# A change to a kernel

A Trainium2 kernel in Tile for eight cores. Each change is traced through the code before it is run; then its result is given, and at the end why.

## The inputs

From the reference program:

~~~python
D_MODEL = 1024
BATCH = 1
SEQ = 1024
DEPTH = 1
GRID_W = 64
HG_HEADS = 4
HG_DK = 128
HG_DV = 128
HG_W = HG_HEADS * HG_DK
HG_CHUNK = 64
AT_HEADS = 8
AT_KV_HEADS = 2
AT_GROUP = AT_HEADS // AT_KV_HEADS
AT_HD = 64
AT_W = AT_HEADS * AT_HD
AT_KV_W = AT_KV_HEADS * AT_HD
Q_BLOCK = 128
ROPE_THETA = 10000.0
ROPE_AXIS_DIM = AT_HD // 2
D_FF = 2816
CONV_W = 3
EPS = 1e-6
IN_SIZES = (HG_W, HG_W, HG_W, HG_W, HG_W,
            AT_W, AT_KV_W, AT_KV_W,
            D_MODEL, D_MODEL)
D_IN = int(sum(IN_SIZES))
IN_SPLITS = tuple(int(v) for v in np.cumsum(IN_SIZES)[:-1])
kernel_name = "hybrid_hgrn2_gqa2drope_convffn_encoder"
_first_inputs = setup_float32
_narrow_inputs = setup_float32
~~~

The reference program's inputs, by name, type and shape, before any split over the cores:

~~~text
x: bfloat16 [1, 1024, 1024]
norm1_g: bfloat16 [1, 1024]
w_in: bfloat16 [1, 1024, 5376]
hg_lb_fwd: bfloat16 [2, 512]
hg_lb_bwd: bfloat16 [2, 512]
hg_onorm_g: bfloat16 [1, 128]
q_norm_g: bfloat16 [1, 64]
k_norm_g: bfloat16 [1, 64]
w_branch_a: bfloat16 [1, 512, 1024]
w_branch_b: bfloat16 [1, 512, 1024]
w_out: bfloat16 [1, 1024, 1024]
norm2_g: bfloat16 [1, 1024]
w_up: bfloat16 [1, 1024, 5632]
conv_w: bfloat16 [1, 3, 5632]
conv_b: bfloat16 [1, 5632]
w_down: bfloat16 [1, 2816, 1024]
~~~

## The kernel

This version passes the check below.

~~~python
from contextlib import ExitStack
import ml_dtypes
import numpy as np
import concourse.bass as bass
from concourse import mybir
BF = mybir.dt.bfloat16
FH = mybir.dt.float16
F32 = mybir.dt.float32
U8 = mybir.dt.uint8
AF = mybir.ActivationFunctionType
OP = mybir.AluOpType
AX = mybir.AxisListType
EPS = 1e-6
GROUPS = [list(range(8))]
def input_shard_spec():
    return {}
def _tables():
    bf = ml_dtypes.bfloat16
    eye = np.eye(128, dtype=np.float32)
    perm = np.stack([eye, eye[::-1]]).astype(bf)
    pos = np.arange(1024)
    inv = 10000.0 ** (-np.arange(0, 32, 2, dtype=np.float32) / 32.0)
    trig = []
    for d in range(2):
        t = pos if d == 0 else 1023 - pos
        cols = []
        for p in (t // 64, t % 64):
            ang = p.astype(np.float32)[:, None] * inv[None, :]
            cols.append((np.cos(ang), np.sin(ang)))
        cos = np.concatenate([cols[0][0], cols[0][0], cols[1][0], cols[1][0]], axis=1)
        sin = np.concatenate([-cols[0][1], cols[0][1], -cols[1][1], cols[1][1]], axis=1)
        cs = np.stack([cos, sin], axis=1)
        trig.append(cs.reshape(8, 128, 128).transpose(1, 0, 2).reshape(128, 1024))
    trig = np.stack(trig).astype(np.float16)
    hm = np.ones((8, 130), np.float32)
    hm[0, 0] = 0
    hm[7, 129] = 0
    core = np.concatenate([hm, (np.arange(8) % 2)[:, None].astype(np.float32)], axis=1).astype(bf)
    p = np.arange(128)
    amask = ((p[:, None] <= p[None, :]) & (p[:, None] // 64 == p[None, :] // 64)).astype(np.uint8)
    return perm, trig, core, amask
def kernel(tc, ins, outs):
    nc = tc.nc
    out = outs[0]
    pid = nc.partition_id()
    dirv = pid % 2
    head = pid // 2
    kvh = pid // 4
    perm_np, trig_np, core_np, amask_np = _tables()
    perm_d = nc.inline_tensor(perm_np, "c_perm")
    trig_d = nc.inline_tensor(trig_np, "c_trig")
    core_d = nc.inline_tensor(core_np, "c_core")
    amask_d = nc.inline_tensor(amask_np, "c_amask")
    x = ins["x"][0]
    w_in = ins["w_in"][0]
    w_up = ins["w_up"][0]
    w_down = ins["w_down"][0]
    V, S, G, T, Y = nc.vector, nc.scalar, nc.gpsimd, nc.tensor, nc.sync
    with ExitStack() as es:
        P = es.enter_context(tc.sbuf_pool(name="P", bufs=1))
        W = es.enter_context(tc.sbuf_pool(name="W", bufs=10))
        esP = ExitStack()
        PS = esP.enter_context(tc.psum_pool(name="PS", bufs=1))
        NB = {"s1": 2, "s2": 2, "pv": 1, "b1": 2, "gx": 1}
        def bank(shape, name="pb", tag="b1"):
            return PS.tile(shape, F32, name=name, tag=tag, bufs=NB[tag])
        esA = ExitStack()
        A = esA.enter_context(tc.sbuf_pool(name="A", bufs=1))
        esX = ExitStack()
        X = esX.enter_context(tc.sbuf_pool(name="X", bufs=1))
        perm = P.tile([128, 128], BF, name="perm")
        ident = P.tile([128, 128], BF, name="ident")
        S.dma_start(out=perm[:], in_=perm_d[bass.ds(dirv, 1), :, :].rearrange("a p f -> p (a f)"))
        S.dma_start(out=ident[:], in_=perm_d[0])
        xt = [X.tile([128, 1024], BF, name="xt%d" % i) for i in range(8)]
        win = X.tile([128, 8, 576], BF, name="win")
        def xload(i):
            Y.dma_start(out=xt[i][:], in_=x[bass.ds((dirv * (7 - 2 * i) + i) * 128, 128), :])
        def wcols(dst0, off, n):
            Y.dma_start(out=win[:, :, dst0:dst0 + n],
                        in_=w_in[:, bass.ds(off, n)].rearrange("(k p) c -> p k c", p=128))
        for i in range(4):
            xload(i)
        wcols(256, 2560 + pid * 64, 64)
        wcols(320, 3072 + kvh * 64, 64)
        wcols(384, 512 + head * 128, 128)
        wcols(512, 3200 + kvh * 64, 64)
        for i in range(4, 8):
            xload(i)
        wcols(0, 1024 + dirv * 512 + head * 128, 128)
        wcols(128, head * 128, 128)
        vrow = P.tile([128, 3, 128], BF, name="vrow")
        V.memset(vrow[0:32, 0, :], 0.0)
        epsc = P.tile([128, 1], F32, name="epsc")
        V.memset(epsc[:], EPS)
        S.dma_start(out=vrow[0:8, 0, :], in_=ins["norm1_g"][0].rearrange("(r f) -> r f", f=128))
        S.preload_act_table_set("natural_log_exp_and_others")
        G.dma_start(out=vrow[16:18, 0, :], in_=ins["hg_lb_fwd"][:, bass.ds(head * 128, 128)])
        G.dma_start(out=vrow[18:20, 0, :], in_=ins["hg_lb_bwd"][:, bass.ds(head * 128, 128)])
        G.dma_start(out=vrow[20:21, 0, :], in_=ins["hg_onorm_g"][:, :])
        G.dma_start(out=vrow[8:16, 0, :], in_=ins["norm2_g"][0].rearrange("(r f) -> r f", f=128))
        gqk = P.tile([128, 2, 64], BF, name="gqk")
        G.dma_start(out=gqk[:, 0, :], in_=ins["q_norm_g"][0:1, :].to_broadcast([128, 64]))
        G.dma_start(out=gqk[:, 1, :], in_=ins["k_norm_g"][0:1, :].to_broadcast([128, 64]))
        trig = A.tile([128, 8, 2, 64], FH, name="trig")
        G.dma_start(out=trig[:], in_=trig_d[bass.ds(dirv, 1), :, :].rearrange("a p (t c d) -> p (a t) c d", t=8, c=2))
        corec = P.tile([128, 131], BF, name="corec")
        G.dma_start(out=corec[:], in_=core_d[bass.ds(pid, 1), :].to_broadcast([128, 131]))
        amask = P.tile([128, 128], U8, name="amask")
        G.dma_start(out=amask[:], in_=amask_d[:, :])
        G.dma_start(out=vrow[0:44, 1, :], in_=ins["conv_w"][0, 0].rearrange("(r f) -> r f", f=128))
        G.dma_start(out=vrow[44:88, 1, :], in_=ins["conv_w"][0, 1].rearrange("(r f) -> r f", f=128))
        G.dma_start(out=vrow[0:44, 2, :], in_=ins["conv_w"][0, 2].rearrange("(r f) -> r f", f=128))
        G.dma_start(out=vrow[44:88, 2, :], in_=ins["conv_b"][0].rearrange("(r f) -> r f", f=128))
        xo = X.tile([128, 1024], BF, name="xo")
        xh = X.tile([2, 1024], BF, name="xh")
        Y.dma_start(out=xo[:], in_=x[bass.ds(pid * 128, 128), :])
        Y.dma_start(out=xh[0:1, :], in_=x[bass.ds((pid * 128 + 1023) % 1024, 1), :])
        Y.dma_start(out=xh[1:2, :], in_=x[bass.ds((pid * 128 + 128) % 1024, 1), :])
        def wtile():
            return W.tile([128, 4096], BF, name="wt", tag="wt")
        gp = []
        for i in range(5):
            t = wtile()
            tv = t[:].rearrange("p (k c) -> p k c", k=8)
            c0 = 2048 if i == 0 else 3328 + (i - 1) * 512
            Y.dma_start(out=tv, in_=w_in[:, c0:c0 + 512].rearrange("(k p) c -> p k c", p=128))
            gp.append(tv)
        wa = wtile()[:].rearrange("p (k c) -> p k c", k=4)
        Y.dma_start(out=wa, in_=ins["w_branch_a"][0].rearrange("(k p) c -> p k c", p=128))
        wb = []
        wbv = ins["w_branch_b"][0].rearrange("(j o p) c -> o p j c", o=2, p=64)
        for o in range(2):
            t = wtile()[:].rearrange("p (k c) -> p k c", k=4)
            Y.dma_start(out=t[0:64], in_=wbv[o])
            wb.append(t)
        wo = []
        for o in range(2):
            t = wtile()[:].rearrange("p (k c) -> p k c", k=4)
            Y.dma_start(out=t, in_=ins["w_out"][0][o * 512:(o + 1) * 512, :].rearrange("(k p) c -> p k c", p=128))
            wo.append(t)
        wu, wd = [None] * 11, [None] * 6
        def load_up(i, t):
            t = t.rearrange("p (k g c) -> p k g c", k=8, g=2)
            for g in range(2):
                c0 = g * 2816 + i * 256
                Y.dma_start(out=t[:, :, g, :], in_=w_up[:, c0:c0 + 256].rearrange("(k p) c -> p k c", p=128))
            wu[i] = t
        def load_down(i, t):
            n = 4 if i < 5 else 2
            t = t.rearrange("p (k c) -> p k c", k=4)
            Y.dma_start(out=t[:, 0:n], in_=w_down[i * 512:i * 512 + n * 128, :].rearrange("(k p) c -> p k c", p=128))
            wd[i] = t
        ffn_order = []
        for i in range(6):
            ffn_order += [(load_up, 2 * i)] + ([(load_up, 2 * i + 1)] if i < 5 else []) + [(load_down, i)]
        onesm = P.tile([128, 128], BF, name="onesm")
        G.memset(onesm[:], 1.0 / 1024)
        onesh = P.tile([128, 128], BF, name="onesh")
        G.memset(onesh[:], 1.0 / 128)
        rmask = A.tile([128, 1024], BF, name="rmask")
        G.memset(rmask[:], 1.0)
        G.memset(rmask[:].rearrange("p (n c) -> p n c", c=64)[:, :, 0:1], 0.0)
        def rsqrt(dst, src, scale=1.0):
            S.activation(dst, src, AF.Ln, scale=scale, bias=epsc[:])
            S.activation(dst, dst, AF.Exp, scale=-0.5)
        uT = P.tile([128, 8, 1024], FH, name="uT", tag="uT")
        stat = A.tile([128, 16], F32, name="stat")
        permr = A.tile([128, 8, 128], FH, name="permr")
        vec = P.tile([128, 24], F32, name="vec")
        g1c, g2c, onc = vec[:, 0:8], vec[:, 8:16], vec[:, 20:21]
        corf = P.tile([128, 131], F32, name="corf")
        hmask, dflag = corf[:, 0:130], corf[:, 130:131]
        lbd = P.tile([128, 8], F32, name="lbd")
        lb, omlb, nomlb = lbd[:, 4:5], lbd[:, 5:6], lbd[:, 6:7]
        sg = A.tile([128, 1024], F32, name="sg")
        qh = A.tile([128, 1024], BF, name="qh")
        tok = A.tile([128, 8, 384], FH, name="tok")
        G.memset(tok[:, :, 320:384], 1.0)
        def sq_act(i):
            jk = A.tile([128, 1024], BF, name="jka", tag="ep")
            S.activation(jk[:], xt[i][:], AF.Square, accum_out=stat[:, i:i + 1])
        def sq_dve(i):
            jk = A.tile([128, 1024], BF, name="jkv", tag="en")
            V.scalar_tensor_tensor(out=jk[:], in0=xt[i][:], scalar=1.0, in1=xt[i][:],
                                   op0=OP.mult, op1=OP.mult, accum_out=stat[:, i:i + 1])
        def rs(i, n):
            rsqrt(stat[:, 8 + i:8 + i + n], stat[:, i:i + n], 1.0 / 1024)
            for ii in range(i, i + n):
                V.tensor_scalar(out=permr[:, ii, :], in0=perm[:], scalar1=stat[:, 8 + ii:9 + ii], scalar2=None, op0=OP.mult)
        def tr(hf):
            for k in range(8):
                pt = bank([128, 512], "tps", "s1" if k % 2 else "s2")
                for q in range(4):
                    T.matmul(pt[:, q * 128:(q + 1) * 128], lhsT=xt[hf * 4 + q][:, k * 128:(k + 1) * 128],
                             rhs=permr[:, hf * 4 + q, :], start=True, stop=True)
                dst = uT[:, k, hf * 512:(hf + 1) * 512]
                if k % 2 == 0:
                    S.activation(dst, pt[:], AF.Copy, scale=g1c[:, k:k + 1])
                else:
                    V.tensor_scalar(out=dst, in0=pt[:], scalar1=g1c[:, k:k + 1], scalar2=None, op0=OP.mult)
        def tokproj(i):
            pp = bank([128, 320], "pp")
            for k in range(8):
                T.matmul(pp[:], lhsT=uT[:, k, i * 128:(i + 1) * 128], rhs=win[:, k, 256:576], start=(k == 0), stop=(k == 7))
            S.activation(tok[:, i, 0:320], pp[:], AF.Copy)
        def proj(hf, w0, tag):
            pf = bank([128, 512], "pf", tag)
            for k in range(8):
                T.matmul(pf[:], lhsT=win[:, k, w0:w0 + 128], rhs=uT[:, k, hf * 512:(hf + 1) * 512],
                         start=(k == 0), stop=(k == 7))
            return pf
        with tc.manual_schedule(engines={mybir.EngineType.Activation, mybir.EngineType.DVE, mybir.EngineType.PE}):
            sq_act(0)
            sq_dve(1)
            sq_act(2)
            vps = bank([128, 32], "vps", "gx")
            T.matmul(vps[:, 0:32], lhsT=vrow[0:32, 0, :], rhs=ident[0:32, 0:32], start=True, stop=True)
            sq_dve(3)
            V.tensor_copy(out=vec[:], in_=vps[:, 0:24])
            rs(0, 4)
            tr(0)
            sq_act(4)
            sq_dve(5)
            tokproj(0)
            tokproj(1)
            sq_act(6)
            sq_dve(7)
            rs(4, 4)
            tokproj(2)
            V.tensor_copy(out=corf[:], in_=corec[:])
            V.tensor_sub(out=lbd[:, 0:1], in0=vec[:, 16:17], in1=vec[:, 17:18])
            V.tensor_sub(out=lbd[:, 1:2], in0=vec[:, 18:19], in1=vec[:, 19:20])
            V.tensor_sub(out=lbd[:, 2:3], in0=lbd[:, 1:2], in1=lbd[:, 0:1])
            V.scalar_tensor_tensor(out=lbd[:, 4:5], in0=lbd[:, 2:3], scalar=dflag, in1=lbd[:, 0:1], op0=OP.mult, op1=OP.add)
            V.tensor_scalar(out=lbd[:, 5:6], in0=lbd[:, 4:5], scalar1=-1.0, scalar2=None, op0=OP.mult)
            tr(1)
            tokproj(3)
        def sigmoid_exp(dst, src, tmp, scale=-1.0):
            S.activation(tmp, src, AF.Exp, scale=scale)
            S.activation(tmp, tmp, AF.Ln, bias=1.0)
            S.activation(dst, tmp, AF.Exp, scale=-1.0)
        sigmoid_exp(lbd[:, 4:6], lbd[:, 4:6], lbd[:, 0:2])
        V.tensor_scalar(out=lbd[:, 6:7], in0=lbd[:, 5:6], scalar1=-1.0, scalar2=None, op0=OP.mult)
        gl = A.tile([128, 1024], F32, name="gl", tag="gl")
        for hf in range(2):
            sl = slice(hf * 512, (hf + 1) * 512)
            pf = proj(hf, 0, "gx" if hf else "pv")
            sigmoid_exp(sg[:, sl], pf[:], gl[:, sl])
        for i in range(4, 8):
            tokproj(i)
        xT = P.tile([128, 8, 130], BF, name="xT")
        for q in range(4):
            pt = bank([128, 2, 128], "xtp", "gx")
            for j in range(2):
                k = q * 2 + j
                T.matmul(pt[:, j, :], lhsT=xo[:, k * 128:(k + 1) * 128], rhs=ident[:], start=True, stop=True)
            S.activation(xT[:, q * 2:q * 2 + 2, 1:129], pt[:], AF.Copy)
        pt = bank([128, 8, 2], "xhp", "gx")
        for k in range(8):
            T.matmul(pt[:, k, :], lhsT=xh[0:2, k * 128:(k + 1) * 128], rhs=ident[0:2, 0:2], start=True, stop=True)
        S.activation(xT[:, :, 0:130:129], pt[:], AF.Copy)
        def rms_T(pool, src, gcol, dst, mask=None, eng=V):
            sq = pool.tile([128, 8, 130], BF, name="rsq", tag="rsq")
            S.activation(sq[:], src[:], AF.Square)
            G.tensor_tensor(out=dst[:], in0=src[:], in1=gcol.unsqueeze(2).to_broadcast([128, 8, 130]), op=OP.mult)
            ps = bank([128, 130], "rps", "gx")
            for k in range(8):
                T.matmul(ps[:], lhsT=onesm[:], rhs=sq[:, k, :], start=(k == 0), stop=(k == 7))
            r = pool.tile([128, 130], F32, name="rst", tag="rst")
            rsqrt(r[:], ps[:])
            if mask is not None:
                V.tensor_tensor(out=r[:], in0=r[:], in1=mask, op=OP.mult)
            eng.tensor_tensor(out=dst[:], in0=dst[:], in1=r[:].unsqueeze(1).to_broadcast([128, 8, 130]), op=OP.mult)
        uO = P.tile([128, 8, 130], FH, name="uO")
        rms_T(X, xT, g1c, uO, eng=G)
        cg = A.tile([128, 8, 2, 64], FH, name="cg")
        sgn = A.tile([128, 8, 2, 64], FH, name="sgn")
        for c in range(2):
            G.tensor_tensor(out=cg[:, :, c, :], in0=trig[:, :, 0, :],
                            in1=gqk[:, c:c + 1, :].to_broadcast([128, 8, 64]), op=OP.mult)
            for ax in range(2):
                for hh in range(2):
                    d0 = ax * 32 + hh * 16
                    s0 = ax * 32 + (1 - hh) * 16
                    G.tensor_tensor(out=sgn[:, :, c, d0:d0 + 16], in0=trig[:, :, 1, d0:d0 + 16],
                                    in1=gqk[:, c:c + 1, s0:s0 + 16].to_broadcast([128, 8, 16]), op=OP.mult)
        qT = A.tile([65, 1024], FH, name="qT")
        kT = A.tile([65, 1024], FH, name="kT")
        G.memset(kT[64:65, :], 1.0)
        for hf in range(2):
            ts = slice(hf * 4, hf * 4 + 4)
            qk = tok[:, ts, 0:128]
            qsq = A.tile([128, 4, 128], BF, name="qsq", tag="qsq", bufs=2)
            V.tensor_tensor(out=qsq[:], in0=qk, in1=qk, op=OP.mult)
            qms = A.tile([128, 8], F32, name="qms", tag="qms", bufs=2)
            V.tensor_reduce(out=qms[:], in_=qsq[:].rearrange("p t (c d) -> p (t c) d", d=64), axis=AX.X, op=OP.add)
            rsqrt(qms[:], qms[:], 1.0 / 64)
            qm2 = qms[:].rearrange("p (t c) -> p t c", c=2)
            V.tensor_scalar(out=qm2[:, :, 0:1], in0=qm2[:, :, 0:1], scalar1=0.125, scalar2=None, op0=OP.mult)
            qn = A.tile([128, 4, 128], FH, name="qn", tag="qn", bufs=2)
            V.tensor_tensor(out=qn[:].rearrange("p t (c d) -> p t c d", d=64),
                            in0=qk.rearrange("p t (c d) -> p t c d", d=64),
                            in1=qm2.unsqueeze(3).to_broadcast([128, 4, 2, 64]), op=OP.mult)
            r1 = A.tile([128, 4, 128], FH, name="r1", tag="r1", bufs=2)
            V.tensor_tensor(out=r1[:], in0=qn[:], in1=cg[:, ts].rearrange("p t c d -> p t (c d)"), op=OP.mult)
            r2 = A.tile([128, 4, 128], FH, name="r2", tag="qsq", bufs=2)
            qn5 = qn[:].rearrange("p t (x h d) -> p (t x) h d", h=2, d=16)
            r25 = r2[:].rearrange("p t (x h d) -> p (t x) h d", h=2, d=16)
            sg5 = sgn[:, ts].rearrange("p t c (x h d) -> p (t c x) h d", h=2, d=16)
            for hh in range(2):
                V.tensor_tensor(out=r25[:, :, hh, :], in0=qn5[:, :, 1 - hh, :], in1=sg5[:, :, hh, :], op=OP.mult)
            qr = A.tile([128, 4, 128], FH, name="qr", tag="qn", bufs=2)
            V.tensor_tensor(out=qr[:], in0=r1[:], in1=r2[:], op=OP.add)
            for c, dstt in ((1, kT), (0, qT)):
                pt = bank([64, 512], "qkp", "s1" if c else "s2")
                for j in range(4):
                    T.matmul(pt[:, j * 128:(j + 1) * 128], lhsT=qr[:, j, c * 64:(c + 1) * 64], rhs=ident[:],
                             start=True, stop=True)
                S.activation(dstt[0:64, hf * 512:(hf + 1) * 512], pt[:], AF.Copy)
        S.activation(gl[:], sg[:], AF.Ln, scale=omlb, bias=lb)
        kk = A.tile([128, 1024], BF, name="kk")
        G.tensor_scalar(out=kk[:], in0=sg[:], scalar1=nomlb, scalar2=omlb, op0=OP.mult, op1=OP.add)
        bc = A.tile([128, 1024], F32, name="bc")
        V.tensor_tensor_scan(out=bc[:], data0=rmask[:], data1=gl[:], initial=0.0, op0=OP.mult, op1=OP.add)
        b3 = bc[:].rearrange("p (n c) -> p n c", c=64)
        bm = A.tile([128, 16, 64], F32, name="bm", tag="gl")
        V.tensor_tensor(out=bm[:], in0=b3, in1=b3[:, :, 31:32].to_broadcast([128, 16, 64]), op=OP.subtract)
        al = A.tile([128, 16], F32, name="al")
        V.tensor_tensor(out=al[:, 0:15].unsqueeze(2), in0=bm[:, 0:15, 63:64], in1=b3[:, 1:16, 31:32], op=OP.add)
        S.activation(al[:, 0:15], al[:, 0:15], AF.Exp)
        ep = A.tile([128, 1024], BF, name="ep", tag="ep")
        en = A.tile([128, 1024], BF, name="en", tag="en")
        bmf = bm[:].rearrange("p n c -> p (n c)")
        S.activation(en[:], bmf, AF.Exp, scale=-1.0)
        kd = A.tile([128, 1024], BF, name="kd")
        V.tensor_tensor(out=kd[:], in0=kk[:], in1=en[:], op=OP.mult)
        for hf in range(2):
            sl = slice(hf * 512, (hf + 1) * 512)
            pq = proj(hf, 128, "gx" if hf else "pv")
            sq_ = A.tile([128, 512], F32, name="sq_", tag="ep" if hf else "sq_")
            sigmoid_exp(sq_[:], pq[:], sq_[:])
            V.tensor_tensor(out=qh[:, sl], in0=pq[:], in1=sq_[:], op=OP.mult)
        S.activation(ep[:], bmf, AF.Exp)
        qd = A.tile([128, 1024], BF, name="qd")
        V.tensor_tensor(out=qd[:], in0=qh[:], in1=ep[:], op=OP.mult)
        esX.close()
        PT = esA.enter_context(tc.sbuf_pool(name="PT", bufs=1))
        nmx = PT.tile([128, 8, 2], F32, name="nmx")
        nmr = PT.tile([128, 8], F32, name="nmr")
        nmb = PT.tile([128, 8], FH, name="nmb")
        aT = PT.tile([64, 1026], BF, name="aT")
        G.memset(aT[:, 0:1026:1025], 0.0)
        rden = PT.tile([64, 1024], F32, name="rden")
        def pass1(hq):
            for i in range(hq * 4, hq * 4 + 4):
                for hf in range(2):
                    ps = bank([128, 512], "smax", "s1")
                    T.matmul(ps[:], lhsT=qT[0:64, i * 128:(i + 1) * 128],
                             rhs=kT[0:64, hf * 512:(hf + 1) * 512], start=True, stop=True)
                    V.tensor_reduce(out=nmx[:, i, hf:hf + 1], in_=ps[:], axis=AX.X, op=OP.max)
            ts = slice(hq * 4, hq * 4 + 4)
            V.tensor_reduce(out=nmr[:, ts], in_=nmx[:, ts, :], axis=AX.X, op=OP.max)
            V.tensor_scalar(out=nmb[:, ts], in0=nmr[:, ts], scalar1=-1.0, scalar2=None, op0=OP.mult)
            pm = bank([128, 512], "pm", "s2")
            for j in range(4):
                i = hq * 4 + j
                T.matmul(pm[64:65, j * 128:(j + 1) * 128], lhsT=nmb[:, i:i + 1], rhs=ident[:], start=True, stop=True)
            S.activation(qT[64:65, hq * 512:(hq + 1) * 512], pm[64:65, :], AF.Copy)
        last_exp = [None]
        def pass2(hq):
            sl = slice(hq * 512, (hq + 1) * 512)
            pv = bank([128, 512], "pv%d" % hq, "pv")
            for kt in range(8):
                ps = bank([128, 512], "sexp", "s2")
                T.matmul(ps[:], lhsT=kT[:, kt * 128:(kt + 1) * 128], rhs=qT[:, sl], start=True, stop=True)
                pe = PT.tile([128, 512], FH, name="pe", tag="pe", bufs=6)
                S.activation(pe[:], ps[:], AF.Exp)
                T.matmul(pv[:], lhsT=tok[:, kt, 256:384], rhs=pe[:], start=(kt == 0), stop=(kt == 7))
            S.activation(rden[:, sl], pv[64:128, :], AF.Ln)
            last_exp[0] = S.activation(rden[:, sl], rden[:, sl], AF.Exp, scale=-1.0).ins
            V.tensor_tensor(out=aT[:, 1 + hq * 512:1 + (hq + 1) * 512], in0=pv[0:64, :], in1=rden[:, sl], op=OP.mult)
        def hgrn_intra():
            kdT = PT.tile([128, 8, 128], BF, name="kdT")
            for q in range(2):
                pt = bank([128, 4, 128], "kdp")
                for j in range(4):
                    i = q * 4 + j
                    T.matmul(pt[:, j, :], lhsT=kd[:, i * 128:(i + 1) * 128], rhs=ident[:], start=True, stop=True)
                S.activation(kdT[:, q * 4:q * 4 + 4, :], pt[:], AF.Copy)
            asb = PT.tile([128, 8, 128], BF, name="asb")
            G.memset(asb[:], 0.0)
            for q in range(2):
                pa = bank([128, 4, 128], "pa")
                for j in range(4):
                    sl = slice((q * 4 + j) * 128, (q * 4 + j + 1) * 128)
                    T.matmul(pa[:, j, :], lhsT=kd[:, sl], rhs=qd[:, sl], start=True, stop=True)
                V.copy_predicated(out=asb[:, q * 4:q * 4 + 4, :], mask=amask[:].unsqueeze(1).to_broadcast([128, 4, 128]), data=pa[:])
            return kdT, asb
        def hgrn_state(kdT, asb):
            tn = PT.tile([128, 16, 128], BF, name="tn")
            wprev = None
            for q in range(2):
                pu = [bank([128, 4, 128], "pu%d" % o) for o in range(2)]
                for j in range(8):
                    n = q * 8 + j
                    if n < 15:
                        hp = (n % 2) * 64
                        T.matmul(pu[n % 2][:, j // 2, :], lhsT=kdT[hp:hp + 64, n // 2, :], rhs=tok[hp:hp + 64, n // 2, 128:256],
                                 start=True, stop=True)
                for j in range(8):
                    n = q * 8 + j
                    if n == 15:
                        continue
                    wst = PT.tile([128, 128], F32, name="wst", tag="wst", bufs=5)
                    if n == 0:
                        V.tensor_copy(out=wst[:], in_=pu[0][:, 0, :])
                    else:
                        V.scalar_tensor_tensor(out=wst[:], in0=wprev[:], scalar=al[:, n - 1:n], in1=pu[n % 2][:, j // 2, :],
                                               op0=OP.mult, op1=OP.add)
                    if n % 2:
                        G.tensor_scalar(out=tn[:, n + 1, :], in0=wst[:], scalar1=al[:, n:n + 1], scalar2=None, op0=OP.mult)
                    else:
                        S.activation(tn[:, n + 1, :], wst[:], AF.Copy, scale=al[:, n:n + 1])
                    wprev = wst
            oT = PT.tile([128, 1026], BF, name="oT")
            G.memset(oT[:, 0:1026:1025], 0.0)
            for hf in range(2):
                po = bank([128, 512], "po")
                for j in range(4):
                    i = hf * 4 + j
                    T.matmul(po[:, j * 128:(j + 1) * 128], lhsT=tok[:, i, 128:256], rhs=asb[:, i, :],
                             start=(j == 0), stop=False, skip_group_check=True)
                for j in range(8):
                    n = hf * 8 + j
                    if n:
                        T.matmul(po[:, j * 64:(j + 1) * 64], lhsT=tn[:, n, :], rhs=qd[:, n * 64:(n + 1) * 64],
                                 start=False, stop=(j == 7), skip_group_check=True)
                S.activation(oT[:, 1 + hf * 512:1 + (hf + 1) * 512], po[:], AF.Copy)
            return oT
        pass1(0)
        kdT, asb = hgrn_intra()
        pass2(0)
        pass1(1)
        oT = hgrn_state(kdT, asb)
        pass2(1)
        snd = P.tile([128, 8, 130], BF, name="snd")
        recv = P.tile([128, 8, 130], BF, name="recv")
        sndb = P.tile([64, 8, 130], BF, name="sndb")
        recvb = P.tile([64, 8, 130], BF, name="recvb")
        for sn, rc, src, eng in ((snd, recv, oT, G), (sndb, recvb, aT, V)):
            for i in range(8):
                slot = dirv * (7 - 2 * i) + i
                eng.tensor_copy(out=sn[:, bass.ds(slot, 1), :], in_=src[:, i * 128:i * 128 + 130].unsqueeze(1))
            with tc.collective(replica_groups=GROUPS, shared_outs=[rc[:]], sems=1) as cc:
                (rsem,) = cc.sems
                inc = cc.remote_dma_broadcast_einops(rc[:], sn[:], remote_sem=rsem, rearrange="R p S f -> S p R f")
                cc.wait_inc(rsem, inc, acquire=[rc[:]])
        vps = bank([128, 176], "vps2", "gx")
        T.matmul(vps[:, 0:88], lhsT=vrow[0:88, 1, :], rhs=ident[0:88, 0:88], start=True, stop=True)
        T.matmul(vps[:, 88:176], lhsT=vrow[0:88, 2, :], rhs=ident[0:88, 0:88], start=True, stop=True)
        cvec = P.tile([128, 176], F32, name="cvec")
        V.tensor_copy(out=cvec[:], in_=vps[:])
        cwc = [cvec[:, 0:44], cvec[:, 44:88], cvec[:, 88:132]]
        cbc = cvec[:, 132:176]
        graw = P.tile([128, 20, 130], BF, name="graw")
        gsig = P.tile([128, 20, 130], BF, name="gsig")
        og = P.tile([128, 4, 130], BF, name="og")
        for i in range(5):
            for c2 in range(2):
                pg = bank([128, 2, 130], "pg", "gx")
                for j in range(2):
                    c = c2 * 2 + j
                    for k in range(8):
                        T.matmul(pg[:, j, :], lhsT=gp[i][:, k, c * 128:(c + 1) * 128], rhs=uO[:, k, :],
                                 start=(k == 0), stop=(k == 7))
                gs = slice(i * 4 + c2 * 2, i * 4 + c2 * 2 + 2)
                S.activation(graw[:, gs, :], pg[:], AF.Copy)
        esA.close()
        esP.close()
        PS = es.enter_context(tc.psum_pool(name="PB", bufs=1))
        NB = {"b1": 5, "gx": 1, "pd": 2}
        ut2 = P.tile([128, 2, 4096], BF, name="ut2", tag="uT")
        W2 = es.enter_context(tc.sbuf_pool(name="W2", bufs=5))
        for i, (ld, a) in enumerate(ffn_order):
            if i < 2:
                ld(a, ut2[:, i, :])
            elif 7 <= i < 12:
                ld(a, W2.tile([128, 4096], BF, name="wt2", tag="wt2")[:])
            else:
                ld(a, wtile()[:])
        B = es.enter_context(tc.sbuf_pool(name="B", bufs=1))
        with tc.manual_schedule(engines={mybir.EngineType.Activation}):
            oh = B.tile([128, 4, 130], BF, name="oh")
            rv = recv[:].rearrange("p (h d) f -> p h d f", d=2)
            V.tensor_tensor(out=oh[:], in0=rv[:, :, 0, 0:130], in1=rv[:, :, 1, 129::-1], op=OP.add)
            osq = B.tile([128, 4, 130], BF, name="osq")
            S.activation(osq[:], oh[:], AF.Square)
            ors = B.tile([128, 4, 130], F32, name="ors")
            oa = B.tile([128, 4, 130], BF, name="oa")
            for q in range(2):
                ps = bank([128, 2, 130], "ops")
                T.matmul(ps[:], lhsT=onesh[:], rhs=osq[:, q * 2:q * 2 + 2, :], start=True, stop=True)
                rsqrt(ors[:, q * 2:q * 2 + 2, :], ps[:])
            S.activation(gsig[:], graw[:], AF.Sigmoid)
            S.preload_act_table_set("natural_log_exp_and_others")
            V.scalar_tensor_tensor(out=og[:], in0=graw[:, 0:4, :], scalar=onc, in1=gsig[:, 0:4, :], op0=OP.mult, op1=OP.mult)
            sga, sgb = gsig[:, 4:12, :], gsig[:, 12:20, :]
            ohg = B.tile([128, 4, 130], BF, name="ohg")
            V.tensor_tensor(out=ohg[:], in0=oh[:], in1=og[:], op=OP.mult)
            V.tensor_tensor(out=oa[:], in0=ohg[:], in1=ors[:], op=OP.mult)
            mT = B.tile([128, 8, 130], BF, name="mT")
            for c2 in range(4):
                pb_ = bank([128, 2, 130], "yb")
                for j in range(2):
                    c = c2 * 2 + j
                    for s in range(8):
                        rhs = recvb[:, s, :] if s % 2 == 0 else recvb[:, s, 129::-1]
                        T.matmul(pb_[:, j, :], lhsT=wb[s % 2][0:64, s // 2, c * 128:(c + 1) * 128], rhs=rhs,
                                 start=(s == 0), stop=(s == 7))
                pa_ = bank([128, 2, 130], "ya")
                for j in range(2):
                    c = c2 * 2 + j
                    for k in range(4):
                        T.matmul(pa_[:, j, :], lhsT=wa[:, k, c * 128:(c + 1) * 128], rhs=oa[:, k, :],
                                 start=(k == 0), stop=(k == 3))
                tb = B.tile([128, 2, 130], F32, name="tb", tag="tb", bufs=2)
                V.tensor_tensor(out=tb[:], in0=pb_[:], in1=sgb[:, c2 * 2:c2 * 2 + 2, :], op=OP.mult)
                ta = B.tile([128, 2, 130], F32, name="ta", tag="ta", bufs=2)
                V.tensor_tensor(out=ta[:], in0=pa_[:], in1=sga[:, c2 * 2:c2 * 2 + 2, :], op=OP.mult)
                V.tensor_tensor(out=mT[:, c2 * 2:c2 * 2 + 2, :], in0=ta[:], in1=tb[:], op=OP.add)
            x2 = B.tile([128, 8, 130], F32, name="x2")
            x2b = B.tile([128, 8, 128], BF, name="x2b")
            for c2 in range(4):
                ps = bank([128, 2, 130], "wo")
                for j in range(2):
                    c = c2 * 2 + j
                    for k in range(8):
                        T.matmul(ps[:, j, :], lhsT=wo[k // 4][:, k % 4, c * 128:(c + 1) * 128], rhs=mT[:, k, :],
                                 start=(k == 0), stop=(k == 7))
                V.tensor_tensor(out=x2[:, c2 * 2:c2 * 2 + 2, :], in0=ps[:], in1=xT[:, c2 * 2:c2 * 2 + 2, :], op=OP.add)
                G.tensor_copy(out=x2b[:, c2 * 2:c2 * 2 + 2, :], in_=x2[:, c2 * 2:c2 * 2 + 2, 1:129])
            hn = B.tile([128, 8, 130], FH, name="hn")
            rms_T(B, x2, g2c, hn, mask=hmask)
            S.preload_act_table_set("silu_and_others")
        hh_ = B.tile([128, 22, 128], BF, name="hh")
        def down(j, hf):
            T.matmul(pd[hf][:], lhsT=hh_[:, j, :], rhs=wd[j // 4][:, j % 4, hf * 512:(hf + 1) * 512],
                     start=False, stop=(j == 21), skip_group_check=True)
        pd = [bank([128, 512], "pd%d" % hf, "pd") for hf in range(2)]
        for hf in range(2):
            for c in range(4):
                T.matmul(pd[hf][:, c * 128:(c + 1) * 128], lhsT=x2b[:, hf * 4 + c, :], rhs=ident[:],
                         start=(c == 0), stop=False, skip_group_check=True)
        for j in range(22):
            ps = bank([128, 2, 130], "up")
            for g in range(2):
                for k in range(8):
                    T.matmul(ps[:, g, :], lhsT=wu[j // 2][:, k, g, (j % 2) * 128:(j % 2) * 128 + 128], rhs=hn[:, k, :],
                             start=(k == 0), stop=(k == 7))
            cv = []
            for g in range(2):
                ct = g * 22 + j
                c0 = B.tile([128, 128], F32, name="c0", tag="c0", bufs=4)
                S.activation(c0[:], ps[:, g, 0:128], AF.Identity, scale=cwc[0][:, ct:ct + 1], bias=cbc[:, ct:ct + 1])
                c1 = B.tile([128, 128], F32, name="c1", tag="c1", bufs=4)
                V.scalar_tensor_tensor(out=c1[:], in0=ps[:, g, 1:129], scalar=cwc[1][:, ct:ct + 1], in1=c0[:],
                                       op0=OP.mult, op1=OP.add)
                c2 = B.tile([128, 128], F32, name="c2", tag="c2", bufs=4)
                V.scalar_tensor_tensor(out=c2[:], in0=ps[:, g, 2:130], scalar=cwc[2][:, ct:ct + 1], in1=c1[:],
                                       op0=OP.mult, op1=OP.add)
                cv.append(c2)
            sl_ = B.tile([128, 128], F32, name="sl_", tag="sl_", bufs=3)
            S.activation(sl_[:], cv[1][:], AF.Silu)
            G.tensor_tensor(out=hh_[:, j, :], in0=cv[0][:], in1=sl_[:], op=OP.mult)
            down(j, 0)
        osb = B.tile([128, 2, 512], BF, name="osb")
        everyt = P.tile([128, 2, 8, 512], BF, name="every", tag="uT")
        everyh = [everyt[:, hf] for hf in range(2)]
        outv = out[0].rearrange("(r p) f -> p r f", p=128)
        for hf in range(2):
            if hf == 1:
                for j in range(22):
                    down(j, 1)
            if hf == 0:
                S.activation(osb[:, 0, :], pd[0][:], AF.Copy)
            else:
                V.tensor_copy(out=osb[:, 1, :], in_=pd[1][:])
            eh = everyh[hf]
            with tc.collective(replica_groups=GROUPS, shared_outs=[eh], sems=1) as cc:
                (rs,) = cc.sems
                inc = cc.remote_dma_broadcast_einops(eh, osb[:, hf, :], remote_sem=rs, repeat="R p f -> S p R f")
                cc.wait_inc(rs, inc, acquire=[eh])
            Y.dma_start(out=outv[:, :, hf * 512:(hf + 1) * 512], in_=eh)
~~~

## The check

Each version is built for the chip and then run in the instruction-level simulator with its race detector on. The run must end, and the outputs must be finite and agree with the reference within bounds. A version can fail by a data race, a semaphore race, a deadlock, NaN or inf, wrong values, a read of memory that it has not written, or a refusal by the build. The simulator fills memory that was never written with NaN and refuses most reads of bytes that still belong to an earlier tile. Tile gives a tile its slot at its first write; tiles of one tag take their slots in the order in which the code first writes them, while other ready work may be reordered; a deadlock over slots is found when the kernel is built.

## Change 1, to the kernel above

~~~diff
--- before.py
+++ after.py
@@ -274,6 +274,13 @@
             eng.tensor_tensor(out=dst[:], in0=dst[:], in1=r[:].unsqueeze(1).to_broadcast([128, 8, 130]), op=OP.mult)
         uO = P.tile([128, 8, 130], FH, name="uO")
         rms_T(X, xT, g1c, uO, eng=G)
+        vps = bank([128, 176], "vps2", "gx")
+        T.matmul(vps[:, 0:88], lhsT=vrow[0:88, 1, :], rhs=ident[0:88, 0:88], start=True, stop=True)
+        T.matmul(vps[:, 88:176], lhsT=vrow[0:88, 2, :], rhs=ident[0:88, 0:88], start=True, stop=True)
+        cvec = P.tile([128, 176], F32, name="cvec")
+        S.activation(cvec[:], vps[:], AF.Copy)
+        cwc = [cvec[:, 0:44], cvec[:, 44:88], cvec[:, 88:132]]
+        cbc = cvec[:, 132:176]
         cg = A.tile([128, 8, 2, 64], FH, name="cg")
         sgn = A.tile([128, 8, 2, 64], FH, name="sgn")
         for c in range(2):
@@ -343,9 +350,27 @@
             V.tensor_tensor(out=qh[:, sl], in0=pq[:], in1=sq_[:], op=OP.mult)
         S.activation(ep[:], bmf, AF.Exp)
         qd = A.tile([128, 1024], BF, name="qd")
-        V.tensor_tensor(out=qd[:], in0=qh[:], in1=ep[:], op=OP.mult)
+        G.tensor_tensor(out=qd[:], in0=qh[:], in1=ep[:], op=OP.mult)
         esX.close()
         PT = esA.enter_context(tc.sbuf_pool(name="PT", bufs=1))
+        graw = P.tile([128, 20, 130], BF, name="graw")
+        gsig = P.tile([128, 20, 130], BF, name="gsig")
+        og = P.tile([128, 4, 130], BF, name="og")
+        def gate_units():
+            for i in range(5):
+                for c2 in range(2):
+                    pg = bank([128, 2, 130], "pg", "gx")
+                    for j in range(2):
+                        c = c2 * 2 + j
+                        for k in range(8):
+                            T.matmul(pg[:, j, :], lhsT=gp[i][:, k, c * 128:(c + 1) * 128], rhs=uO[:, k, :],
+                                     start=(k == 0), stop=(k == 7))
+                    gs = slice(i * 4 + c2 * 2, i * 4 + c2 * 2 + 2)
+                    S.activation(graw[:, gs, :], pg[:], AF.Copy)
+                    yield
+        units = gate_units()
+        def fill():
+            next(units, None)
         nmx = PT.tile([128, 8, 2], F32, name="nmx")
         nmr = PT.tile([128, 8], F32, name="nmr")
         nmb = PT.tile([128, 8], FH, name="nmb")
@@ -359,6 +384,8 @@
                     T.matmul(ps[:], lhsT=qT[0:64, i * 128:(i + 1) * 128],
                              rhs=kT[0:64, hf * 512:(hf + 1) * 512], start=True, stop=True)
                     V.tensor_reduce(out=nmx[:, i, hf:hf + 1], in_=ps[:], axis=AX.X, op=OP.max)
+                if i not in (0, 1):
+                    fill()
             ts = slice(hq * 4, hq * 4 + 4)
             V.tensor_reduce(out=nmr[:, ts], in_=nmx[:, ts, :], axis=AX.X, op=OP.max)
             V.tensor_scalar(out=nmb[:, ts], in0=nmr[:, ts], scalar1=-1.0, scalar2=None, op0=OP.mult)
@@ -423,6 +450,8 @@
                     else:
                         S.activation(tn[:, n + 1, :], wst[:], AF.Copy, scale=al[:, n:n + 1])
                     wprev = wst
+                    if j % 4 == 3:
+                        fill()
             oT = PT.tile([128, 1026], BF, name="oT")
             G.memset(oT[:, 0:1026:1025], 0.0)
             for hf in range(2):
@@ -444,6 +473,8 @@
         pass1(1)
         oT = hgrn_state(kdT, asb)
         pass2(1)
+        for _ in units:
+            pass
         snd = P.tile([128, 8, 130], BF, name="snd")
         recv = P.tile([128, 8, 130], BF, name="recv")
         sndb = P.tile([64, 8, 130], BF, name="sndb")
@@ -456,26 +487,6 @@
                 (rsem,) = cc.sems
                 inc = cc.remote_dma_broadcast_einops(rc[:], sn[:], remote_sem=rsem, rearrange="R p S f -> S p R f")
                 cc.wait_inc(rsem, inc, acquire=[rc[:]])
-        vps = bank([128, 176], "vps2", "gx")
-        T.matmul(vps[:, 0:88], lhsT=vrow[0:88, 1, :], rhs=ident[0:88, 0:88], start=True, stop=True)
-        T.matmul(vps[:, 88:176], lhsT=vrow[0:88, 2, :], rhs=ident[0:88, 0:88], start=True, stop=True)
-        cvec = P.tile([128, 176], F32, name="cvec")
-        V.tensor_copy(out=cvec[:], in_=vps[:])
-        cwc = [cvec[:, 0:44], cvec[:, 44:88], cvec[:, 88:132]]
-        cbc = cvec[:, 132:176]
-        graw = P.tile([128, 20, 130], BF, name="graw")
-        gsig = P.tile([128, 20, 130], BF, name="gsig")
-        og = P.tile([128, 4, 130], BF, name="og")
-        for i in range(5):
-            for c2 in range(2):
-                pg = bank([128, 2, 130], "pg", "gx")
-                for j in range(2):
-                    c = c2 * 2 + j
-                    for k in range(8):
-                        T.matmul(pg[:, j, :], lhsT=gp[i][:, k, c * 128:(c + 1) * 128], rhs=uO[:, k, :],
-                                 start=(k == 0), stop=(k == 7))
-                gs = slice(i * 4 + c2 * 2, i * 4 + c2 * 2 + 2)
-                S.activation(graw[:, gs, :], pg[:], AF.Copy)
         esA.close()
         esP.close()
         PS = es.enter_context(tc.psum_pool(name="PB", bufs=1))
~~~

### Trace

1. Hunks in order.
 - Hunk 1: `vps2` (tag "gx"), its two matmuls and `cvec` move up to just after `rms_T(X, xT, g1c, uO, eng=G)`. The evacuation becomes `S.activation(cvec[:], vps[:], AF.Copy)`, where it was `V.tensor_copy`.
 - Hunk 2: the `qd` product moves from V to G. `graw`, `gsig` and `og` are made after `esX.close()`. The gate projection becomes the generator `gate_units`, with `fill()` as `next(units, None)`.
 - Hunk 3: `pass1` calls `fill()` for `i not in (0, 1)`.
 - Hunk 4: `hgrn_state` calls `fill()` when `j % 4 == 3`.
 - Hunk 5: `for _ in units: pass` comes after `pass2(1)`.
 - Hunk 6: the old blocks after the collectives go away.

2. `vps2` operands. `vrow[0:88, 1, :]` is filled by two DMAs, rows 0:44 from `conv_w[0, 0]` and rows 44:88 from `conv_w[0, 1]`. Plane 2 gets `conv_w[0, 2]` and `conv_b` in the same rows. All four are issued on G near the top, before the moved matmuls in code order, so Tile has the read-after-write edges. `ident[0:88, 0:88]` comes from the first DMAs on S. No row from 88 on is read. The output is 176 fp32 columns, 704 bytes, in one 2 KiB bank. The second matmul's `start=True` clears the bits of the bank; does that hurt columns 0:88? The Trainium skill's PSUM page says the bits are cleared and not the data, and nothing accumulates onto those columns later. Both matmuls are single-shot, so this closes.

3. `cvec`. ScalarE may read PSUM and write SBUF; the data are fp32 to fp32 with a Copy. The readers `cwc` and `cbc` sit in the FFN loop, far later, under the same names. The name `vps` was used before for the 32-column tile, whose only reader `V.tensor_copy(out=vec[:], in_=vps[:, 0:24])` is traced in the manual block above, so rebinding loses nothing. Copy is a filler function present in every table set, so the activation set is not disturbed.

4. Order on tag "gx", with one slot. New code order: `vps`, `pf` with hf=1, four `xtp`, `xhp`, `rps`, `vps2`, `pq` with hf=1, then ten `pg`. Does any tile need a later one on the tag before it can be released?
 - `rps` is released by the `rsqrt` read on S.
 - `vps2` is released by the `cvec` copy, which needs only DMAs made at the start.
 - `pq` with hf=1 is released by `sigmoid_exp` and the `qh` product. Its `sq_` takes tag "ep" there, after the `jka` squares and before `ep` itself; that sequence is untouched.
 - Each `pg` is released by its own `graw` copy.
 No tile waits on a successor, so there is no cycle on the slot.

5. `qd` on G. `qh`, `ep` and `qd` are bf16 tiles in pool A, all SBUF, with shape [128, 1024]. GpSimd has no PSUM access, and none is asked for. `qh` is written by V from `pq`, and `ep` by S; both come before. The readers are the `pa` and `po` matmuls. The skill's GPSIMD page warns that consecutive Pool instructions do not order the eight cores among themselves. Here both inputs come from other engines and the consumer is PE, so each dependency crosses engines and gets a wait from Tile. A neighbour on G is `G.memset(aT[:, 0:1026:1025], 0.0)`, which may take old X space and so waits for X readers. Those readers are `xt`, `win`, `xo`, `xh`, `rsq` and `rst` users, and none of them depends on `qd`. No cycle follows.

6. Counting the generator. It yields after each of 5 × 2 = 10 units.
 - `pass1(0)`: i = 0 and 1 skip, i = 2 and 3 fill, so units 0 and 1.
 - `pass1(1)`: i = 4, 5, 6, 7, so units 2 to 5.
 - `hgrn_state`, q=0: j=3 and j=7 give units 6 and 7. q=1: j=3 (n=11) gives unit 8. At j=7, n is 15 and `continue` leaves before `fill()`.
 That makes 9. Is the tenth lost? `for _ in units` resumes after the ninth yield, runs i=4, c2=1 and then ends. Slices for that last unit are `gs = slice(18, 20)`; the first is 0:2 and a middle one (i=2, c2=0) is 8:10. All 20 rows of `graw` are written before `S.activation(gsig[:], graw[:], AF.Sigmoid)`.

7. Late binding. `bank` looks up `PS` and `NB` when called. Both are rebound only after `esP.close()`, and every unit has run by then, so each `pg` lands in the old pool under tag "gx". `c`, `k`, `j` and `i` are locals of the generator and do not disturb the loops of `pass1` or `hgrn_state`. `fill` is defined before both are called.

8. Interleaved PSUM use. Bank budget: 2+2+1+2+1 = 8, unchanged. A `pg` unit between matmuls of `smax` or after `pu` writes a bank of its own. Could its `start=True` break an open group? In `hgrn_state` it is traced between chain steps that read `pu`, before `po` opens, and even if Tile moves it into an open `pv` or `po` group, the zero region is the "gx" bank alone. Within `pg`, eight matmuls of j=0 end before j=1 starts, and 2×130 fp32 is 1040 bytes. That closes.

9. Readiness of `uO` and `gp`. `uO` is written on G inside `rms_T`, ahead of all units. The five `gp` loads and five other W loads fill exactly 10 slots, so none waits for a release. The later FFN loads into W wait for the `gp` readers, which are now earlier; Y therefore waits for less than before.

10. Space. Fixed pool sums in bytes per partition: P 44102 (with `cvec` 704, `graw` and `gsig` 10400, `og` 1040), W 81920, A 53440, X 32296, together 211758 before padding, against about 208 KiB, 212992. The margin is small, so does the change move it? Every tile keeps its pool, tag, shape and dtype, so each pool's sum is the same. PT needs about 25 KB, less than the X it follows. If space were instead taken as tiles come alive, `cvec` alone would be added while X is open, and the live subset is within the same sum.

11. Collectives. `snd`, `recv`, `sndb`, `recvb`, their semaphores and `wait_inc` lines are unaltered. The removed block held no explicit wait. After the collectives comes `esA.close()`; the last readers of `oT` and `aT` are the send copies, and writes of later pools into the closed pools' space wait for the users of the closed pool they overlap. The move leaves `graw` in P, outside the closed pools.

12. Forecast. No fault survived. The riskiest new accesses are the interleaved `pg` tiles on the single "gx" slot. They are closed by the in-order release through `S.activation(graw[:, gs, :], pg[:], AF.Copy)` and by the drain `for _ in units` ahead of `esP.close()`. Values stay the same as before, since the arithmetic and dtypes are kept. The version should pass; the residual doubt is the tight SBUF sum and the scheduler's choice of order.

Verdict before the run: it passes the check (chance of passing: 92 in 100).

### Result

The version passed the check.

## Why change 1 passed

A near version read memory that it had not written, or went out of bounds:

~~~text
concourse.bass_interp.WorkerFailure: Worker process crashed during simulation: 1 (exit code 1), 2 (exit code 1), 3 (exit code 1), 4 (exit code 1), 5 (exit code 1), 6 (exit code 1), 7 (exit code 1), 8 (exit code 1)
Worker 1 raised RuntimeError: Attempt to read data for sbuf tensor graw_623 (id: 87) accessed memory that's partially uninitialized
(The other workers' errors are in this exception's `raised`, and on stderr.)
~~~

From that version to this one:

~~~diff
--- before.py
+++ after.py
@@ -474,4 +474,6 @@
         oT = hgrn_state(kdT, asb)
         pass2(1)
+        for _ in units:
+            pass
         snd = P.tile([128, 8, 130], BF, name="snd")
         recv = P.tile([128, 8, 130], BF, name="recv")
~~~

The change turns the gate loop into a generator, so a block of `graw` is written only when something calls `next`. `gate_units` has 5 × 2 = 10 units of two rows each. The calls of `fill()` make nine of them:
- `pass1(0)` gives two (i = 2, 3).
- `pass1(1)` gives four.
- `hgrn_state` gives three, because at q=1, j=7 the index n is 15 and `continue` leaves before `if j % 4 == 3`.

The tenth unit (i=4, c2=1, `gs` 18:20) runs only through `for _ in units: pass`, the lines by which the near version differs. Without them, `S.activation(gsig[:], graw[:], AF.Sigmoid)` reads all 20 rows with two unwritten. The only other reader of `graw`, the `og` product, takes rows 0:4, which the first two units write, so this is the read behind "sbuf tensor graw_623 … partially uninitialized"; the message names the tensor, not the instruction.

The rule comes from the code and the message: a generator's body runs only as far as it is pulled, and the simulator refuses most reads of unwritten bytes, this one by `S.activation` among them. The earlier kernel ran plain loops over all ten blocks, which protected it.

The drain also stands before `esP.close()`, so the last `pg` still uses the old PSUM pool's "gx" slot.

On a chip. No chip run of this version is shown, and a pass in the simulator leaves that open.

The trace in hindsight. Step 6 decided it: its count of nine fills, the `continue` at n = 15 and the tenth unit's slice 18:20 recount exactly, and the near version's message, that `graw` is partially uninitialized, agrees with the one missing unit. Step 10's sums recount too: 44102 + 81920 + 53440 + 32296 = 211758 bytes. The result settles, for the build and the simulator, the two doubts left in step 12: the space fits and the scheduler's order on the single "gx" slot completes.

To carry over. When a loop that fills a buffer is made a generator pulled from other loops, count the pulls with every `continue` and skip condition, and check that a drain runs the remainder before the whole buffer is read and before its pools close.
